# A change to a kernel

A Trainium2 kernel in raw Bass. Each change is traced through the code before it is run; then its result is given, and at the end why.

## The inputs

From the reference program:

~~~python
D_MODEL = 1024
BATCH = 1
SEQ = 1024
DEPTH = 1
DEC_BATCH = 8
DEC_SEQ = 1
PAST_LEN = 8192
PAGE_SIZE = 128
HEAD_DIM = 64
D_MIX = D_MODEL
SSD_HEADS = 8
SSD_D = SSD_HEADS * HEAD_DIM
SSD_GROUPS = 2
SSD_HEADS_PER_GROUP = SSD_HEADS // SSD_GROUPS
SSD_STATE = 128
SSD_CONV = 4
SSD_CONV_CH = SSD_D + 2 * SSD_GROUPS * SSD_STATE
SSD_CHUNK = 128
NSA_HEADS = 8
NSA_KV_HEADS = 2
NSA_GQA = NSA_HEADS // NSA_KV_HEADS
NSA_D = NSA_HEADS * HEAD_DIM
KV_D = NSA_KV_HEADS * HEAD_DIM
CMP_BLOCK = 64
CMP_HIDDEN = 128
SEL_BLOCK = 64
TOP_N = 16
WINDOW = 512
Q_BLOCK = 128
ROT_DIM = HEAD_DIM // 4
ROPE_THETA = 500000.0
N_EXPERTS = 64
TOP_K = 6
N_EXPERT_GROUPS = 8
TOPK_GROUPS = 4
D_EXPERT = 256
D_SHARED = 256
ROUTED_SCALE = 2.5
MOE_BLOCK = 128
DEEPNORM_ALPHA = (2.0 * DEPTH) ** 0.25
DEEPNORM_BETA = (8.0 * DEPTH) ** -0.25
LN_EPS = 1e-5
RMS_EPS = 1e-5
NEG = -1e30
FORCED_SCORE = 1e4
D_IN = sum(IN_SIZES)
kernel_name = 'hymba_ssd_nsa_moe_deepnorm_step'
~~~

The reference program's inputs, by name, type and shape:

~~~text
x_prompt: float32 [1, 1024, 1024]
x_sample: float32 [8, 1, 1024]
cache_kv_cmp: float32 [1, 640, 128, 2, 2, 64]
cache_kv_sel: float32 [1, 640, 128, 2, 2, 64]
page_table: int32 [8, 64]
cache_kv_win: float32 [1, 8, 512, 2, 2, 64]
state_ssm: float32 [1, 8, 8, 64, 128]
state_conv: float32 [1, 8, 3, 1024]
emb_ln_g: float32 [1024]
emb_ln_b: float32 [1024]
w_in: float32 [1, 1024, 2848]
conv_w: float32 [1, 4, 1024]
conv_b: float32 [1, 1024]
dt_bias: float32 [1, 8]
a_log: float32 [1, 8]
d_skip: float32 [1, 8]
ssd_norm_w: float32 [1, 512]
cmp_pe: float32 [1, 2, 64, 64]
cmp_w1: float32 [1, 2, 64, 64, 128]
cmp_b1: float32 [1, 2, 128]
cmp_w2: float32 [1, 2, 128, 64]
cmp_b2: float32 [1, 2, 64]
w_out: float32 [1, 1024, 1024]
ln1_g: float32 [1, 1024]
ln1_b: float32 [1, 1024]
router_w: float32 [1, 1024, 64]
router_bias: float32 [1, 64]
exp_w_gate: float32 [1, 64, 1024, 256]
exp_w_up: float32 [1, 64, 1024, 256]
exp_w_down: float32 [1, 64, 256, 1024]
sh_w_gate: float32 [1, 1024, 256]
sh_w_up: float32 [1, 1024, 256]
sh_w_down: float32 [1, 256, 1024]
ln2_g: float32 [1, 1024]
ln2_b: float32 [1, 1024]
~~~

## The kernel

This version passes the check below. Parts that the changes do not touch are left out, as marked.

~~~python
from contextlib import ExitStack
import numpy as np
import concourse.bass as bass
from concourse import mybir
F32 = mybir.dt.float32
I32 = mybir.dt.int32
U32 = mybir.dt.uint32
ALU = mybir.AluOpType
ACT = mybir.ActivationFunctionType
AX = mybir.AxisListType
P = 128
D = 1024
DC = D // P
SEQ = 1024
NT = SEQ // P
NS = 8
NTOK = SEQ + NS
PAST = 8192
PAGE = 128
# ... lines 20 to 24 left out
KV = 256
# ... lines 26 to 34 left out
def bcast(ap, shape):
    return ap.to_broadcast(shape)
# ... lines 37 to 47 left out
def project(nc, k, d):
    with ExitStack() as ctx:
# ... lines 50 to 80 left out
        hT_in_psum, hT_ready = sem("hT_in_psum"), sem("hT_ready")
# ... lines 82 to 90 left out
        def _(sp):
# ... lines 92 to 96 left out
            for n, (a, b) in enumerate(((C_KV, C_WG), (C_Q, C_KV), (C_WG, C_Z), (C_X, D_IN), (C_Z, C_X))):
# ... lines 98 to 217 left out
        def _(pe):
# ... lines 219 to 221 left out
            def tile(t, R):
                pe.wait_ge(xn_ready, t + 1)
                pe.wait_ge(heads_out, t + 1)
                for c in range(DC):
                    last = nc.tensor.transpose(pT[:, c // 4, (c % 4) * P:(c % 4) * P + R],
                                               xn[0:R, c * P:(c + 1) * P], k.ident[0:R, 0:R])
                last.then_inc(hT_in_psum, 1)
                pe.wait_ge(hT_ready, t + 1)
# ... lines 230 to 265 left out
            def side_by_side(streams, done):
                for c in range(DC):
                    for j, (out, c0, n) in enumerate(streams):
# ... lines 269 to 275 left out
            def sample_tile():
# ... lines 277 to 279 left out
                for c in range(DC):
                    last = nc.tensor.transpose(pT[:, c // 4, (c % 4) * P:(c % 4) * P + NS],
                                               xn[0:NS, c * P:(c + 1) * P], k.ident[0:NS, 0:NS])
                last.then_inc(hT_in_psum, 1)
                pe.wait_ge(hT_ready, t + 1)
# ... lines 285 to 294 left out
                for c in range(DC):
                    last = nc.tensor.transpose(pX[:, 0, c * NS:(c + 1) * NS], xbc_rows[:, c * P:(c + 1) * P], k.ident[0:NS, 0:NS])
                last.then_inc(xbc_turned, 1)
# ... lines 298 to 310 left out
        def _(act):
# ... lines 312 to 317 left out
            def tile(t, R, xbc_dst, first=False):
                act.wait_ge(hT_in_psum, t + 2)
                for i in range(2):
                    last = nc.scalar.copy(hT[:, i * 4:i * 4 + 4, 0:R],
                                          pT[:, i, :].rearrange("p (c r) -> p c r", r=P)[:, :, 0:R])
                last.then_inc(hT_ready, 1)
# ... lines 324 to 331 left out
                at = bass.ds(t * P, R)
                nc.scalar.copy(k.qT[:, :, at], pT[:, 0, :].rearrange("p (c r) -> p c r", r=P)[:, :, 0:R])
                turned = pT[:, 1, :].rearrange("p (c r) -> p c r", r=P)[:, :, 0:R]
                nc.scalar.activation(k.qrT[:, :, at], turned, ACT.Copy, scale=-SCALE)
                nc.scalar.copy(k.kselT[:, at], pKV[:, 0:R])
                nc.scalar.copy(k.kwinT[:, at], pKV[:, P:P + R]).then_inc(heads_out, 1)
# ... lines 338 to 345 left out
            for i in range(2):
                last = nc.scalar.copy(hT[:, i * 4:i * 4 + 4, 0:NS], pT[:, i, :].rearrange("p (c r) -> p c r", r=P)[:, :, 0:NS])
            last.then_inc(hT_ready, 1)
# ... lines 349 to 363 left out
            at = bass.ds(t * P, NS)
            nc.scalar.copy(k.qT[:, :, at], pT[:, 0, :].rearrange("p (c r) -> p c r", r=P)[:, :, 0:NS])
            nc.scalar.copy(k.qrT[:, :, at], pT[:, 1, :].rearrange("p (c r) -> p c r", r=P)[:, :, 0:NS])
            nc.scalar.copy(k.kselT[:, at], pKV[:, 0:NS])
            nc.scalar.copy(k.kwinT[:, at], pKV[:, P:P + NS]).then_inc(heads_out, 1)
# ... lines 369 to 383 left out
def load_prompt_pages(sp, k, d):
    at = SEQ // PAGE * KV
    sp.dma_start(k.prompt_pages[:, at:at + KV], d["pe_page"]).then_inc(k.prompt_loaded, 16)
# ... lines 387 to 398 left out
def ssd(nc, k, d):
    with ExitStack() as ctx:
# ... lines 401 to 433 left out
        pR = [ps(f"ssd_pR{i}", [P, 512]) for i in range(2)]
# ... lines 435 to 511 left out
        def _(v):
# ... lines 513 to 542 left out
            nc.vector.tensor_scalar(sp4[:], sp1[:], 0.0, None, ALU.is_equal)
# ... lines 544 to 639 left out
            bank = (pB, pR[0], pR[1], pS)
# ... lines 641 to 660 left out
        def _(act):
# ... lines 662 to 684 left out
            def exps(c):
                for h in range(8):
                    if h % 4 == 0:
                        act.wait_ge(r_done, 2 * c + h // 4 + 1)
                    ex = nc.scalar.activation(Em[:, h], pR[h // 4][:, (h % 4) * P:(h % 4 + 1) * P], ACT.Exp, bias=nac[:, c, h:h + 1])
# ... lines 690 to 717 left out
        def _(pe):
# ... lines 719 to 727 left out
            def decays(c):
                for half in range(2):
                    nc.tensor.matmul(pR[half][:].rearrange("p (a l) -> p a l", l=P), k.ident[:],
                                     bcast(mneg[:].rearrange("p (a l) -> p a l", a=1), [P, 4, P]), start=True, stop=False)
                    for h in range(4 * half, 4 * half + 4):
                        mm = nc.tensor.matmul(pR[half][:, (h % 4) * P:(h % 4 + 1) * P], bcast(pr[:, c, 1, h:h + 1], [P, P]),
# ... lines 734 to 801 left out
            bank = (pB, pR[0], pR[1], pS)
# ... lines 803 to 811 left out
GP = 32
# ... lines 813 to 817 left out
def compress(nc, k, d):
    with ExitStack() as ctx:
# ... lines 820 to 855 left out
        def load_pages(eng, b, h, x, share, loaded):
            for i in range(*share, PB):
                _, pages = nc.values_load_multi_w_load_instructions(
                    pt[0:1, bass.ds(b * NPAGE + (h * GP + i), PB)], engines=[eng.engine],
                    min_val=0, max_val=d["cache_kv_cmp"].shape[0] // PAGE - 1,
                    skip_runtime_bounds_check_because="a page table names pages of the pool")
                for n, page in enumerate(pages):
                    at = (i + n) * KV
                    eng.dma_start(X[x][:, at:at + KV],
                                  d["cache_kv_cmp"][bass.ds(page * PAGE, PAGE)]).then_inc(loaded[x], 16)
        @block.sync
        def _(sp):
# ... lines 868 to 873 left out
            def step(b, h, x, n, last):
# ... lines 875 to 878 left out
        def _(g):
# ... lines 880 to 882 left out
            def step(b, h, x, n, last):
# ... lines 884 to 893 left out
        def _(pe):
# ... lines 895 to 905 left out
            def layer2(b):
                pe.wait_ge(kv_copied, b + 1)
                for h in range(2):
                    pe.wait_ge(hid_ready[h], b + 2)
                    at = h * GP * 2
                    for g in range(2):
                        nc.tensor.matmul(pk[g * 64:g * 64 + 64, at:at + 2 * GP], w2[:, 0], hid[h][:, 0, g],
                                         start=True, stop=True)
                        mm = nc.tensor.matmul(pv[at:at + 2 * GP, g * 64:g * 64 + 64], hid[h][:, 1, g], w2[:, 1],
# ... lines 915 to 917 left out
            def step(b, h, x, n, last):
# ... lines 919 to 927 left out
        def _(act):
# ... lines 929 to 931 left out
            def silu(h, npages):
                for kv in range(2):
                    src = ph[h][:, kv * P:kv * P + 4 * npages].rearrange("f (gb h) -> f h gb", h=2)
                    nc.scalar.activation(hid[h][:, kv, :, 0:2 * npages], src, ACT.Silu, bias=b1p[:, kv:kv + 1])
                act.drain().then_inc(hid_ready[h], 1)
# ... lines 937 to 941 left out
            silu(1, NPP)
            load_pages(act, 1, 0, 2, ACT_PAGES, pages_loaded)
            def step(b, h, x, n, last):
                act.wait_ge(pages_used[x], n + 2)
                act.wait_ge(kv_in_psum, b + 1)
                silu(h, GP)
                with (act.If(last) if last is not None else ExitStack()):
# ... lines 949 to 971 left out
def attend(nc, k, d):
    with ExitStack() as ctx:
# ... lines 974 to 1018 left out
        through = {}
# ... lines 1020 to 1075 left out
        def _(pe):
# ... lines 1077 to 1104 left out
            def values(s):
# ... lines 1106 to 1142 left out
            for s in range(NP_ + 1):
# ... lines 1144 to 1149 left out
                if s:
                    values(s - 1)
# ... lines 1152 to 1155 left out
        def _(v):
# ... lines 1157 to 1172 left out
            def mask_and_max(s, gr):
                br, n = pairs[s][1], chunks(s) * P
                at = (s % 2) * 2 + gr
# ... lines 1176 to 1181 left out
                nc.vector.tensor_tensor_reduce(Sm[s % 2][gr][:, 0:n], pS[gr][:].rearrange("p a b -> p (a b)")[:, 0:n], mask,
                                               1.0, -NEG, ALU.add, ALU.min, nm[:, at:at + 1])
# ... lines 1184 to 1242 left out
        def _(act):
            def exp(s, gr):
                t, br, c = pairs[s]
                n = chunks(s) * P
                at = (s % 2) * 2 + gr
# ... lines 1248 to 1250 left out
                nc.scalar.activation(Sm[s % 2][gr][:, 0:n], Sm[s % 2][gr][:, 0:n], ACT.Exp, bias=nm[:, at:at + 1], scale=-1.0,
# ... lines 1252 to 1294 left out
def load_window(sp, k, d):
    for a in range(2):
        for gr in range(2):
            at = a * P + gr * HD
            sp.dma_start(k.window[:, a, gr, 0:QR], d["cache_kv_win"][:, :, at:at + HD].rearrange("b (j r) e -> (b j) r e", r=QR)
# ... lines 1300 to 1307 left out
def sample(nc, k, d):
    with ExitStack() as ctx:
# ... lines 1310 to 1340 left out
        pA, pB, pC, pD = (ps(f"smp_p{c}", [P, 512]) for c in "ABCD")
# ... lines 1342 to 1365 left out
        def _(sp):
            for n in range(4):
                for a in range(2):
                    at = a * P + (n // 2) * HD
                    sp.dma_start(selected[n][NJ - 1:P:NJ, a],
                                 bcast(d["kv_sel_sample"][:, at:at + HD].rearrange("b (r e) -> b r e", r=1), [NS, QR, HD])
# ... lines 1372 to 1392 left out
        def _(pe):
# ... lines 1394 to 1410 left out
            def scores(s):
# ... lines 1412 to 1420 left out
                if s < 2:
                    if s:
                        pe.wait_ge(o_copied, s)
                    mm = nc.tensor.matmul(pD[:, 256:384], q2[0:HD, gr, 0].rearrange("p x h c -> p (x h c)"), own_KT[:, gr],
                                          start=True, stop=True)
                mm.then_inc(scored, 1)
            def turn_p(s):
# ... lines 1428 to 1431 left out
                if s < 2:
                    mm = nc.tensor.transpose(pD[:, 384:512], Sm[s % 2][:, 8 * P:9 * P], k.ident[:])
                mm.then_inc(p_turned, 1)
            def values(s):
# ... lines 1436 to 1439 left out
                for i in range(8):
                    for part in range(4):
                        cols = slice(part * 32, part * 32 + 32)
                        mm = nc.tensor.matmul(pD[cols, 0:HD], PT[:, i, cols], values_of(s, i)[:, part // 2, part % 2],
                                              start=(i == 0), stop=(i == 7))
                    if i == 0 and s < 2:
                        nc.tensor.matmul(pD[0:32, 0:HD], own_PT[:, 0:32], k.window[:, 1, s, QR], start=False, stop=False)
# ... lines 1447 to 1459 left out
            for gr in range(2):
                for c in range(4):
                    mm = nc.tensor.transpose(pD[:, gr * 32 + c * 8:gr * 32 + c * 8 + 8],
# ... lines 1463 to 1474 left out
            for b in range(NS):
                for gr in range(2):
                    at = b * 8 + gr * 4
                    mm = nc.tensor.matmul(pA[0:64, at:at + 4], k.vc_s[:, b, gr], sPT[:, at:at + 4], start=True, stop=True)
# ... lines 1479 to 1486 left out
            values(0)
            scores(1)
            turn_p(1)
            values(1)
            turn_keys(2)
            scores(2)
            for s in range(2, NU):
# ... lines 1494 to 1498 left out
                values(s)
# ... lines 1500 to 1518 left out
        def _(act):
# ... lines 1520 to 1534 left out
            def copy_out(s):
                act.wait_ge(valued, s + 1)
                nc.scalar.copy(Oall[:, s], pD[:, 0:HD]).then_inc(o_copied, 1)
# ... lines 1538 to 1562 left out
        def _(v):
# ... lines 1564 to 1566 left out
            def mask_and_max(s):
# ... lines 1568 to 1573 left out
                if s < 2:
                    nc.vector.tensor_tensor_reduce(Sm[s % 2][:, 8 * P:9 * P], pD[:, 256:384], mask_own[:], 1.0, -NEG,
# ... lines 1576 to 1579 left out
            def copy_high(s):
                v.wait_ge(p_turned, s + 1)
                if s < 2:
                    nc.vector.tensor_copy(own_PT[:], pD[:, 384:512])
# ... lines 1584 to 1610 left out
            for h in range(2):
                for x in range(2):
                    part = slice(h * 64, h * 64 + 64)
                    nc.vector.tensor_scalar(q2[part, :, x, x, h], pD[part, 0:64].rearrange("p (g c) -> p g c", g=2), -SCALE, None,
# ... lines 1615 to 1641 left out
            for gr in range(2):
                v.drain()
                nc.vector.tensor_scalar(oh[:], iota[:], blk[:, gr:gr + 1], None, ALU.is_equal)
# ... lines 1645 to 1701 left out
            for br, src in enumerate((pA[0:8], pS[0:8, 1], pS[0:8, 0])):
# ... lines 1703 to 1709 left out
NE, TOPK, NGRP, KGRP = 64, 6, 8, 4
NBLK = (NTOK * TOPK + NE * (P - 1)) // P + 1
MIN_BLK = NTOK * TOPK // P
FE = 256
def alloc_routing(nc, ctx, k):
# ... lines 1715 to 1717 left out
    k.slot_w = sb("slot_weight", [P, NBLK])
    k.plan = sb("block_plan", [1, P], I32)
def route(nc, k, d):
    with ExitStack() as ctx:
# ... lines 1722 to 1726 left out
            k.sems.append(ctx.enter_context(nc.semaphore(name)))
            return k.sems[-1]
        wr = sb("router_sb", [P, DC, P])
        sgu, sd = sb("shared_gu", [P, DC, 2 * FE]), sb("shared_down", [P, 2, D])
        gain, bias, rbias = sb("ln1_g_sb", [P, D]), sb("ln1_b_sb", [P, D]), sb("router_bias_sb", [P, NE])
        mx, xr = sb("mix_tile", [P, D]), sb("res_tile", [P, D])
        xs = sb("x1_tiles", [P, NT + 1, D])
        acc = [sb(f"acc_tile{u}", [P, D]) for u in range(2)]
        mT, xT = sb("mixT", [P, DC, P]), sb("x1T", [P, NT + 1, DC, P])
        hs, eg, hT = ([sb(f"{n}{u}", shape) for u in range(2)] for n, shape in (("sh_h", [P, FE]), ("sh_e", [P, FE]), ("sh_hT", [P, 2, P])))
        stats, mv, rstd = sb("stats1", [P, 2, 6]), sb("mv1", [P, 2]), sb("rstd1", [P, 2])
        mhalf, eps = sb("mhalf1", [P, 1]), sb("eps1", [P, 1])
        sc_, bi = sb("scores", [P, NE]), sb("biased", [P, NE])
        g8, gs, gt, gi, gif = sb("grp_top", [P, 8, 8]), sb("grp_score", [P, 8]), sb("grp_sorted", [P, 8]), sb("grp_idx", [P, 8], U32), sb("grp_idx_f", [P, 8])
        gk, keep = sb("grp_oh", [P, 8, KGRP]), sb("grp_keep", [P, 8])
        et, ei, ef = sb("exp_top", [P, 8]), sb("exp_idx", [P, 8], U32), sb("exp_choice", [P, NT + 1, TOPK])
        io64, lt, thr = sb("iota64", [P, NE]), sb("mask_lt", [P, P]), sb("block_starts", [P, 16])
        oh, ohw = sb("choice_oh", [P, TOPK, NE]), sb("choice_prod", [P, TOPK, NE])
        ws = sb("w_sum", [P, 2])
        mask, pre, dst = sb("chosen", [P, NT + 1, NE]), sb("tokens_before", [P, NT + 1, NE]), sb("dest_all", [P, NT + 1, NE])
        cmp_, nbl, incl = sb("cnt_cmp", [P, NE, 16]), sb("n_blocks_e", [P, NE]), sb("blocks_incl", [P, NE])
        dstf = sb("dest_f", [P, NT + 1, TOPK])
        chosen_w = sb("choice_weight", [P, NT + 1, TOPK])
        blkf, slotf = sb("dest_block", [P, NT + 1, TOPK]), sb("dest_in_block", [P, NT + 1, TOPK])
        tokf = sb("tok_f", [P, NT + 1])
        in_block = [sb(f"block_oh{u}", [P, TOPK, 2, NBLK]) for u in range(2)]
        at_slot = [sb(f"slot_oh{u}", [P, TOPK, P]) for u in range(2)]
        vacant = sb("vacant", [P, NBLK])
        ip, ble, be = sb("iota_p", [P, 1]), sb("blk_cmp", [P, NE]), sb("blk_expert", [P, 1])
        half_counts = sb("half_counts", [1, NE])
        io128 = sb("slot_in_block", [P, P])
# ... lines 1758 to 1764 stand in the diff
            sem(n) for n in ("r_stats", "r_rstd", "x1_ready", "x1_in_psum", "x1T_ready", "router_done", "gu_done"))
        silu_ready, h_ready, h_in_psum, hT_ready, down_done, acc_ready, r_free = (
            sem(n) for n in ("sh_silu_ready", "sh_h_ready", "sh_h_in_psum", "sh_hT_ready", "sh_down_done", "acc_ready", "router_read"))
        dv, pp, choices_ready, placed = (sem(n) for n in ("d_steps", "p_steps", "choice_onehots", "placed"))
        scores_ready, x1_stored, sums_read = sem("scores_ready"), sem("x1_stored"), sem("mask_sums_read")
        acc_stored = [sem(f"acc_stored{u}") for u in range(2)]
        block = ctx.enter_context(nc.Block())
        rows_of = [P] * NT + [NS]
        def quarter(bank, j):
            return bank[32 * j:32 * j + NS, j // 2, (j % 2) * 256:(j % 2 + 1) * 256]
        def of_sample(j):
            return pT[32 * j:32 * j + NS, NT % 2, j * P:(j + 1) * P]
        @block.sync
        def _(sp):
            def load(t):
                R = rows_of[t]
                if t:
                    sp.wait_ge(mix_in_psum, t)
                sp.dma_start(mx[0:R], d["mix"][t * P:t * P + R]).then_inc(mix_loaded, 16)
                if t:
                    sp.wait_ge(in_used, t)
                sp.dma_start(xr[0:R], d["xres"][t * P:t * P + R]).then_inc(xr_loaded, 16)
            load(0)
            for dst_, src in ((gain, bcast(d["ln1_g"], [P, D])), (bias, bcast(d["ln1_b"], [P, D])),
                              (rbias, bcast(d["router_bias"], [P, NE])), (wr, d["router_w"].rearrange("(c p) n -> p c n", p=P)),
                              (sgu[:, :, 0:FE], d["sh_gate"].rearrange("(c p) n -> p c n", p=P)),
                              (sgu[:, :, FE:2 * FE], d["sh_up"].rearrange("(c p) n -> p c n", p=P)),
                              (sd, d["sh_down"].rearrange("(c p) n -> p c n", p=P)), (io64, d["iota"][:, 0:NE]), (io128, d["iota"]),
                              (lt, d["mask_lt"]), (thr, d["block_starts"]), (tokf, d["token_ids"]), (ip, d["iota_p"])):
                sp.dma_start(dst_[:] if not isinstance(dst_, bass.AP) else dst_, src).then_inc(consts, 16)
            for t, R in enumerate(rows_of):
# ... lines 1796 to 1799 left out
            for t, R in enumerate(rows_of):
# ... lines 1801 to 1819 left out
        def _(pe):
# ... lines 1821 to 1844 left out
                            mm = nc.tensor.matmul(pO[0:R, n], mT[:, c, 0:R], k.w_out[:, c, n * 512:(n + 1) * 512],
                                                  start=(c == 0), stop=(c == DC - 1))
                mm.then_inc(proj_done, 1)
            def turn_x1(t):
                R = rows_of[t]
                pe.wait_ge(x1_ready, t + 1)
                if t:
                    pe.wait_ge(x1T_ready, t)
                turn(pD, xs[0:R, t], R, x1_in_psum)
            def router(t):
                R = rows_of[t]
                pe.wait_ge(x1T_ready, t + 1)
                if t:
                    pe.wait_ge(scores_ready, t)
                for c in range(DC):
                    mm = nc.tensor.matmul(pR[0:R], xT[:, t, c, 0:R], wr[:, c], start=(c == 0), stop=(c == DC - 1))
                mm.then_inc(router_done, 1)
            def gate_up(t):
                R = rows_of[t]
                if t >= 2:
                    pe.wait_ge(h_ready, t - 1)
                for c in range(DC):
                    if t == NT:
                        for j in range(4):
                            mm = nc.tensor.matmul(of_sample(j), xT[:, t, c, 0:R], sgu[:, c, j * P:(j + 1) * P],
                                                  start=(c == 0), stop=(c == DC - 1))
                    else:
                        mm = nc.tensor.matmul(pT[0:R, t % 2], xT[:, t, c, 0:R], sgu[:, c], start=(c == 0), stop=(c == DC - 1))
                mm.then_inc(gu_done, 1)
            def turn_h(t):
                R = rows_of[t]
# ... lines 1876 to 1883 stand in the diff
            def down(t):
                R = rows_of[t]
# ... lines 1886 to 1891 stand in the diff
                            mm = nc.tensor.matmul(quarter(pO, j), hT[t % 2][:, c, 0:R], sd[:, c, j * 256:(j + 1) * 256],
                                                  start=(c == 0), stop=(c == 1))
                else:
                    for n in range(2):
                        for c in range(2):
                            mm = nc.tensor.matmul(pO[0:R, n], hT[t % 2][:, c, 0:R], sd[:, c, n * 512:(n + 1) * 512],
                                                  start=(c == 0), stop=(c == 1))
                mm.then_inc(down_done, 1)
            def place(t):
                R = rows_of[t]
                pe.wait_ge(choices_ready, t + 1)
                for c in range(TOPK):
                    mm = nc.tensor.matmul(pG[:, 0:2 * NBLK], at_slot[t % 2][0:R, c],
                                          in_block[t % 2][0:R, c].rearrange("p a n -> p (a n)"),
                                          start=(t == 0 and c == 0), stop=(t == NT and c == TOPK - 1))
                mm.then_inc(placed, 1)
            pe.wait_ge(k.w_out_loaded, 16)
            for a in range(NT + 3):
                if a <= NT:
                    turn_mix(a)
                if a == 2:
                    pe.wait_ge(consts, 16 * 13)
                if a >= 2:
                    router(a - 2)
                if a == NT + 1:
                    gate_up(0)
                if a <= NT:
# ... lines 1919 to 1926 stand in the diff
            for i, (a, b) in enumerate(((0, 512), (512, (NT + 1) * NE))):
# ... lines 1928 to 1967 stand in the diff
                for n in range(2):
                    last = nc.scalar.copy(dst[:, n * 4:n * 4 + 4, 0:R], src[:, n, :].rearrange("p (c r) -> p c r", r=P)[:, :, 0:R])
                act.drain().then_inc(done, 1)
            def silu(t):
                R = rows_of[t]
                act.wait_ge(gu_done, t + 1)
                if t >= 2:
                    act.wait_ge(h_ready, t - 1)
                if t == NT:
                    nc.scalar.activation(eg[t % 2][0:R, 0:P], of_sample(0), ACT.Silu)
                    nc.scalar.activation(eg[t % 2][0:R, P:FE], of_sample(1), ACT.Silu)
                    act.drain().then_inc(silu_ready, 1)
                else:
                    nc.scalar.activation(eg[t % 2][0:R], pT[0:R, t % 2, 0:FE], ACT.Silu).then_inc(silu_ready, 1)
            def hidden_turned(t):
                R = rows_of[t]
                act.wait_ge(h_in_psum, t + 1)
                if t >= 2:
# ... lines 1986 to 1991 stand in the diff
                        act.wait_ge(proj_done, a)
                    turned(mT, pT, rows_of[a], mixT_ready)
                if a >= 2:
                    t, R = a - 2, rows_of[a - 2]
                    act.wait_ge(router_done, t + 1)
                    if t:
                        act.wait_ge(r_free, t)
                    nc.scalar.activation(sc_[0:R], pR[0:R, 0:NE], ACT.Exp, scale=-1.0).then_inc(scores_ready, 1)
# ... lines 2000 to 2007 stand in the diff
                    silu(t + 3)
        @block.vector
        def _(v):
            v.memset(mask[:], 0.0)
            v.memset(ef[:], 0.0)
            v.memset(chosen_w[:], 0.0)
            v.wait_ge(consts, 16 * 13)
            v.drain()
            nc.vector.tensor_scalar(tokf[:], tokf[:], 1.0, None, ALU.add)
            v.drain()
            def e3(ap, shape):
                return bcast(ap, shape)
            def norm(t, R):
                v.wait_ge(proj_done, t + 1)
                v.wait_ge(xr_loaded, t * 16 + 16)
                x = xs[0:R, t]
                if t == NT:
                    for j in range(4):
                        nc.vector.tensor_copy(x[:, j * 256:(j + 1) * 256], quarter(pO, j))
                    v.drain()
                nc.vector.scalar_tensor_tensor(out=x, in0=xr[0:R], scalar=ALPHA,
                                               in1=x if t == NT else pO[0:R].rearrange("p a b -> p (a b)"),
                                               op0=ALU.mult, op1=ALU.add)
                v.drain().then_inc(in_used, 1)
                for i in range(2):
                    nc.vector.bn_stats(stats[0:R, i, :], x[:, i * 512:(i + 1) * 512])
                v.drain()
                nc.vector.bn_aggr(mv[0:R, :], stats[0:R])
                v.drain().then_inc(stats_ready, 1)
                nc.vector.scalar_tensor_tensor(out=x, in0=x, scalar=mv[0:R, 0:1], in1=gain[0:R, :], op0=ALU.subtract, op1=ALU.mult)
# ... lines 2038 to 2041 left out
            def product(t):
                R = rows_of[t]
                v.wait_ge(silu_ready, t + 1)
                if t >= 2:
                    v.wait_ge(h_in_psum, t - 1)
                if t == NT:
                    for j in range(2):
                        nc.vector.tensor_copy(hs[t % 2][0:R, j * P:(j + 1) * P], of_sample(2 + j))
                    v.drain()
                nc.vector.tensor_tensor(hs[t % 2][0:R], eg[t % 2][0:R], hs[t % 2][0:R] if t == NT else pT[0:R, t % 2, FE:2 * FE],
                                        ALU.mult)
                v.drain().then_inc(h_ready, 1)
            def add_shared(t):
                R = rows_of[t]
                v.wait_ge(down_done, t + 1)
                if t >= 2:
                    v.wait_ge(acc_stored[t % 2], 16 * (t // 2))
                a = acc[t % 2][0:R]
                if t == NT:
                    for j in range(4):
                        nc.vector.tensor_copy(a[:, j * 256:(j + 1) * 256], quarter(pO, j))
                    v.drain()
                nc.vector.scalar_tensor_tensor(out=a, in0=xs[0:R, t], scalar=ALPHA,
                                               in1=a if t == NT else pO[0:R].rearrange("p a b -> p (a b)"),
                                               op0=ALU.mult, op1=ALU.add)
                v.drain().then_inc(acc_ready, 1)
            def choose(t, R):
                v.wait_ge(scores_ready, t + 1)
# ... lines 2070 to 2086 left out
                nc.vector.tensor_tensor(gk[0:R], e3(io64[0:R, 0:8].rearrange("p (g a) -> p g a", a=1), [R, 8, KGRP]),
                                        e3(gif[0:R, 0:KGRP].rearrange("p (a j) -> p a j", a=1), [R, 8, KGRP]), ALU.is_equal)
                v.drain()
                nc.vector.tensor_reduce(keep[0:R], gk[0:R], AX.X, ALU.add)
                v.drain()
                b3 = bi[0:R].rearrange("p (g e) -> p g e", e=8)
                k3 = e3(keep[0:R].rearrange("p (g a) -> p g a", a=1), [R, 8, 8])
                nc.vector.tensor_tensor(b3, b3, k3, ALU.mult)
                nc.vector.tensor_scalar(gs[0:R], keep[0:R], 1.0, 1e30, ALU.subtract, ALU.mult)
                v.drain()
                nc.vector.tensor_tensor(b3, b3, e3(gs[0:R].rearrange("p (g a) -> p g a", a=1), [R, 8, 8]), ALU.add)
                v.drain()
                nc.vector.max(et[0:R], bi[0:R])
                v.drain()
                nc.vector.max_index(ei[0:R], et[0:R], bi[0:R])
                v.drain()
                efs = ef[0:R, bass.ds(t, 1)].rearrange("p a c -> p (a c)")
                nc.vector.tensor_copy(efs, ei[0:R, 0:TOPK])
                v.drain()
                i3 = e3(io64[0:R].rearrange("p (a e) -> p a e", a=1), [R, TOPK, NE])
                nc.vector.tensor_tensor(oh[0:R], i3, e3(ef[0:R, bass.ds(t, 1)].rearrange("p a c -> p c a"), [R, TOPK, NE]),
                                        ALU.is_equal)
                v.drain()
                nc.vector.tensor_reduce(mask[0:R, bass.ds(t, 1)].rearrange("p a e -> p (a e)"),
                                        oh[0:R].rearrange("p c e -> p e c"), AX.X, ALU.add)
                nc.vector.tensor_tensor(ohw[0:R], oh[0:R], e3(sc_[0:R].rearrange("p (a e) -> p a e", a=1), [R, TOPK, NE]), ALU.mult)
                v.drain().then_inc(r_free, 1)
                wt = chosen_w[0:R, bass.ds(t, 1)].rearrange("p a c -> p (a c)")
                nc.vector.tensor_reduce(wt, ohw[0:R], AX.X, ALU.add)
                v.drain()
                nc.vector.tensor_reduce(ws[0:R, 0:1], wt, AX.X, ALU.add)
                v.drain()
                nc.vector.reciprocal(ws[0:R, 1:2], ws[0:R, 0:1])
                v.drain()
# ... lines 2121 to 2132 stand in the diff
            d2 = dst[:].rearrange("p t e -> p (t e)")
            p2 = pre[:].rearrange("p t e -> p (t e)")
            nc.vector.tensor_copy(d2[:, 0:512], pD[:, 0])
            nc.vector.tensor_copy(d2[:, 512:TE], pD[:, 1, 0:TE - 512])
            v.memset(pre[:, 0], 0.0)
            v.drain()
            for t in range(NT):
                src = pO[:, 0, t * NE:(t + 1) * NE] if t < 8 else pO[:, 1, 0:NE]
                nc.vector.tensor_tensor(pre[:, t + 1], pre[:, t], src, ALU.add)
                v.drain()
# ... lines 2143 to 2148 stand in the diff
            nc.vector.tensor_reduce(nbl[:], cmp_[:], AX.X, ALU.add)
            v.drain()
            nc.vector.tensor_tensor_scan(incl[:], k.ones[:, 0:NE], nbl[:], 0.0, ALU.mult, ALU.add)
            v.drain()
            nc.vector.tensor_tensor(nbl[:], incl[:], nbl[:], ALU.subtract)
            nc.vector.tensor_scalar(ble[:], incl[:], ip[:, 0:1], None, ALU.is_le)
            v.drain()
            nc.vector.tensor_reduce(be[:], ble[:], AX.X, ALU.add)
            nc.vector.tensor_scalar(nbl[:], nbl[:], float(P), None, ALU.mult)
            v.drain()
            nc.vector.tensor_scalar(be[:], be[:], float(NE - 1), None, ALU.min)
# ... lines 2160 to 2166 stand in the diff
                v.drain()
                nc.vector.tensor_tensor(oh[:], oh[:], e3(dst[:, t].rearrange("p (a e) -> p a e", a=1), [P, TOPK, NE]), ALU.mult)
# ... lines 2169 to 2179 stand in the diff
            v.drain()
            nc.vector.tensor_scalar(blkf[:], blkf[:], 12582912.0, None, ALU.subtract)
            v.drain()
            nc.vector.scalar_tensor_tensor(out=slotf[:], in0=blkf[:], scalar=-float(P), in1=dstf[:], op0=ALU.mult, op1=ALU.add)
            v.drain()
# ... lines 2185 to 2200 stand in the diff
            nc.vector.tensor_scalar(half_counts[:, 0:NBLK // 2], io64[0:1, 0:NBLK // 2], 2.0, incl[0:1, NE - 1:NE], ALU.mult, ALU.is_lt)
            v.drain()
            nc.vector.tensor_reduce(ws[0:1, 0:1], half_counts[:, 0:NBLK // 2], AX.X, ALU.add)
            v.drain()
            nc.vector.tensor_tensor(ws[0:1, 1:2], incl[0:1, NE - 1:NE], ws[0:1, 0:1], ALU.subtract)
            v.drain()
            nc.vector.tensor_copy(k.plan[:, P - 3:P - 1], ws[0:1, 0:2])
            v.memset(k.toks[:, NBLK:P], 0)
            v.wait_ge(placed, NT + 1)
            nc.vector.tensor_copy(k.slot_w[:], pG[:, NBLK:2 * NBLK])
            nc.vector.tensor_scalar(vacant[:], pG[:, 0:NBLK], 0.0, None, ALU.is_equal)
            nc.vector.tensor_scalar(ip[:], ip[:], float(NTOK + 1), None, ALU.add)
            v.drain()
# ... lines 2214 to 2221 stand in the diff
        def sb(name, shape, dt=F32):
            return ctx.enter_context(nc.sbuf_tensor(name, shape, dt))
        def ps(name, shape):
            return ctx.enter_context(nc.psum_tensor(name, shape, F32))
        def sem(name):
            k.sems.append(ctx.enter_context(nc.semaphore(name)))
            return k.sems[-1]
        def two(make, name, *a):
            return [make(f"{name}{u}", *a) for u in range(2)]
        wg, wu, wd = two(sb, "e_gate", [P, DC, FE]), two(sb, "e_up", [P, DC, FE]), two(sb, "e_down", [P, 2, D])
        xg, xT = two(sb, "e_x", [P, D]), two(sb, "e_xT", [P, DC, P])
        gather_rows, add_rows = two(sb, "gather_rows", [P, 1], I32), two(sb, "add_rows", [P, 1], I32)
        sg, hid, hT = two(sb, "e_silu", [P, FE]), two(sb, "e_h", [P, FE]), two(sb, "e_hT", [P, 2, P])
        ysb = two(sb, "e_y", [P, 2, 512])
        pT = ps("e_pT", [P, 2, 512])
        pG, pY = two(ps, "e_pG", [P, 512]), two(ps, "e_pY", [P, 2, 512])
        gu_loaded, down_loaded, gathered = two(sem, "gu_loaded"), two(sem, "down_loaded"), two(sem, "x_gathered")
        y_added, ysb_free = sem("y_added"), sem("ysb_free")
        gather_staged, add_staged = sem("gather_rows_staged"), sem("add_rows_staged")
        gather_begun, add_begun = sem("gather_begun"), sem("add_begun")
        x_turned, xT_act, xT_dve, gu_done, silu_ready, h_ready, down_done, y_act, y_dve = (
            sem(n) for n in ("x_turned", "xT_act", "xT_dve", "e_gu_done", "e_silu_ready", "e_h_ready", "e_down_done", "y_act", "y_dve"))
        h_turned, hT_ready = sem("e_h_turned"), sem("e_hT_ready")
        gain, bias = sb("ln2_g_sb", [P, D]), sb("ln2_b_sb", [P, D])
        acc, out = sb("f_acc", [P, NT + 1, D]), sb("f_out", [P, NT + 1, D])
        stats, mv = sb("stats2", [P, 2, 2, 6]), sb("mv2", [P, NT + 1, 2])
        rstd, var, diag = sb("rstd2", [P, NT + 1]), sb("var_and_eps", [P, NT + 1]), sb("diag_rstd", [P, 4, P])
        total, spread = sb("f_sum", [P, NT + 1]), sb("f_sum_of_squares", [P, NT + 1])
        minus_mean, eps, mhalf = sb("minus_mean", [P, NT + 1]), sb("eps2", [P, 1]), sb("mhalf2", [P, 1])
        acc_loaded = [sem(f"f_acc_loaded{t}") for t in range(NT + 1)]
        ln_loaded, mv_by_act, mv_by_dve, rstd_ready, diag_ready, summed, out_by_act, out_by_dve, out_stored = (
# ... lines 2253 to 2262 left out
        def number_of_blocks(eng):
            return plan_entry(eng, P - 1, 1, NBLK)
        def plan_entry(eng, at, low, high):
            return eng.value_load(k.plan[0:1, at:at + 1], min_val=low, max_val=high)
        def pairs_of_blocks(eng, nb, body):
# ... lines 2268 to 2270 left out
            with eng.Fori(1, NBLK // 2 // GROUP) as group:
# ... lines 2272 to 2317 left out
        def _(g):
# ... lines 2319 to 2355 left out
            for t in norm_order:
                R = rows_of[t]
                if t in stats_by_act:
                    g.wait_ge(mv_by_act, stats_by_act.index(t) + 1)
                else:
                    g.wait_ge(mv_by_dve, stats_by_dve.index(t) + 1)
# ... lines 2362 to 2366 left out
        def _(pe):
# ... lines 2368 to 2377 left out
            def gate_up(n, i, u):
                pe.wait_ge(xT_act, n + 1)
                pe.wait_ge(xT_dve, n + 1)
                pe.wait_ge(gu_loaded[u], i * 32 + 32)
                for w, at in ((wg, 0), (wu, FE)):
                    for c in range(DC):
                        mm = nc.tensor.matmul(pG[u][:, at:at + FE], xT[u][:, c], w[u][:, c], start=(c == 0), stop=(c == DC - 1))
                mm.then_inc(gu_done, 1)
# ... lines 2386 to 2390 left out
            def down(n, i, u):
                pe.wait_ge(hT_ready, n + 1)
                pe.wait_ge(down_loaded[u], i * 16 + 16)
                for h in range(2):
                    for f in range(2):
                        mm = nc.tensor.matmul(pY[u][:, h], hT[u][:, f], wd[u][:, f, h * 512:(h + 1) * 512],
                                              start=(f == 0), stop=(f == 1))
                mm.then_inc(down_done, 1)
            turn(0, 0, 0)
            gate_up(0, 0, 0)
            turn(1, 0, 1)
            turn_hidden(0, 0)
            def pair(i, first):
                for u in range(2):
                    n = i * 2 + u
                    nxt = i + u
                    with pe.If(nb > n):
                        with pe.If(nb > n + 1):
                            gate_up(n + 1, nxt, 1 - u)
                        with pe.If(nb > n + 2):
                            turn(n + 2, i + 1, u)
                        down(n, i, u)
# ... lines 2413 to 2434 left out
        def _(act):
            nb = number_of_blocks(act)
            def silu(n, u):
                act.wait_ge(gu_done, n + 3)
                nc.scalar.activation(sg[u][:], pG[u][:, 0:FE], ACT.Silu).then_inc(silu_ready, 1)
            def hidden_turned(n, u):
                act.wait_ge(h_turned, n + 1)
                nc.scalar.copy(hT[u][:], pG[u][:, 0:FE].rearrange("p (f r) -> p f r", r=P)).then_inc(hT_ready, 1)
            x_half(act, nc.scalar.copy, xT_act, 0, 0, 0)
            silu(0, 0)
            x_half(act, nc.scalar.copy, xT_act, 0, 1, 1)
            hidden_turned(0, 0)
            def pair(i, first):
                for u in range(2):
                    n = i * 2 + u
                    with act.If(nb > n):
                        with act.If(nb > n + 1):
                            silu(n + 1, 1 - u)
# ... lines 2453 to 2471 left out
            def sum_out(n):
                t = by_pe[n]
                act.wait_ge(summed, n + 1)
                for h in range(2):
                    last = nc.scalar.copy(out[:, t, h * 512:(h + 1) * 512], sum_halves[n][h])
                last.then_inc(out_by_act, 1)
# ... lines 2478 to 2487 left out
        def _(v):
# ... lines 2489 to 2517 left out
            def centre(t):
                R = rows_of[t]
                if t in stats_by_act:
                    v.wait_ge(mv_by_act, stats_by_act.index(t) + 1)
# ... lines 2522 to 2525 left out
            def to_pe(n):
                t = by_pe[n]
                centre(t)
                v.wait_ge(rstd_ready, norm_order.index(t) + 1)
                nc.vector.tensor_scalar(diag[:, n], k.ident[:], rstd[:, t:t + 1], None, ALU.mult)
                v.drain().then_inc(diag_ready, 1)
            def scale_and_shift(t):
                R = rows_of[t]
                centre(t)
                v.wait_ge(rstd_ready, norm_order.index(t) + 1)
# ... lines 2536 to 2684 left out
~~~

## The check

Each version is built for the chip and then run in the instruction-level simulator with its race detector on. The run must end, and the outputs must be finite and agree with the reference within bounds. A version can fail by a data race, a semaphore race, a deadlock, NaN or inf, wrong values, a read of memory that it has not written, or a refusal by the build. The simulator fills memory that was never written with NaN and refuses most reads of bytes that still belong to an earlier tile. The race detector takes semaphore waits and drains, with what follows from them, as order. Queue order serves between TensorE's matmuls and transposes, except in the row-tile case below; on another engine it does not order a compute instruction's write after an earlier compute instruction's read, whatever the distance. It also counts as data races, when nothing orders them, two engines on one PSUM bank and 32-partition quadrant, reads included; two matmuls from different row tiles of one tiling mode into one bank and quadrant; and two Pool instructions in which different Q7 cores both read or both write the same 16 partitions, the cores being counted from each operand's start partition. A wait on an engine's compute instruction covers its earlier compute instructions. Most reads of SBUF or PSUM bytes last written under another tensor's name are refused, padding included.

## Change 1, to the kernel above

~~~diff
--- before.py
+++ after.py
@@ -1758,7 +1758,7 @@
         pT = ps("r_pT", [P, 2, 512])
         pO, pD = ps("r_pO", [P, 2, 512]), ps("r_pD", [P, 2, 512])
         pRH, pG = ps("r_pRH", [P, 512]), ps("r_pG", [P, 512])
-        pR, pH = pRH[:, 0:P], pD[:, 0, 0:2 * P]
+        pR, pH = pRH[:, 0:P], pRH[:, P:3 * P]
         consts, mix_loaded, xr_loaded, mix_in_psum, mixT_ready, proj_done, in_used = (
             sem(n) for n in ("r_consts", "mix_loaded", "xr_loaded", "mix_in_psum", "mixT_ready", "proj_done", "in_used"))
         stats_ready, rstd_ready, x1_ready, x1_in_psum, x1T_ready, router_done, gu_done = (
@@ -1876,8 +1876,6 @@
                 pe.wait_ge(h_ready, t + 1)
                 if t:
                     pe.wait_ge(hT_ready, t)
-                else:
-                    pe.wait_ge(sums_read, 1)
                 for c in range(2):
                     mm = nc.tensor.transpose(pH[:, c * P:c * P + R], hs[t % 2][0:R, c * P:(c + 1) * P], k.ident[0:R, 0:R])
                 mm.then_inc(h_in_psum, 1)
@@ -1886,6 +1884,8 @@
                 pe.wait_ge(hT_ready, t + 1)
                 if t:
                     pe.wait_ge(acc_ready, t)
+                else:
+                    pe.wait_ge(sums_read, 1)
                 if t == NT:
                     for c in range(2):
                         for j in range(4):
@@ -1919,8 +1919,9 @@
                     project_mix(a)
                 if 1 <= a <= NT + 1:
                     turn_x1(a - 1)
-                if a == NT + 1:
-                    gate_up(1)
+            gate_up(1)
+            gate_up(2)
+            turn_h(0)
             pe.wait_ge(dv, 1)
             pe.wait_ge(in_used, NT + 1)
             m2 = mask[:].rearrange("p t e -> p (t e)")
@@ -1928,40 +1929,41 @@
                 nc.tensor.matmul(pD[:, i, 0:b - a], lt[:], m2[:, a:b], start=True, stop=True)
                 mm = nc.tensor.matmul(pO[:, i, 0:b - a], k.ones[:], m2[:, a:b], start=True, stop=True)
             mm.then_inc(pp, 1)
-            gate_up(2)
-            turn_h(0)
             gate_up(3)
+            turn_h(1)
             down(0)
+            gate_up(4)
+            turn_h(2)
             pe.wait_ge(dv, 2)
             pe.wait_ge(scores_ready, NT + 1)
             nc.tensor.transpose(pR[0:1], be[:], k.ident[:]).then_inc(pp, 1)
-            turn_h(1)
-            gate_up(4)
             down(1)
-            turn_h(2)
             gate_up(5)
+            turn_h(3)
             down(2)
+            gate_up(6)
+            turn_h(4)
+            down(3)
             place(0)
-            turn_h(3)
-            gate_up(6)
+            gate_up(7)
+            turn_h(5)
             place(1)
+            down(4)
+            gate_up(8)
+            turn_h(6)
             place(2)
-            down(3)
+            down(5)
             place(3)
-            turn_h(4)
-            gate_up(7)
+            turn_h(7)
+            down(6)
             place(4)
             place(5)
-            down(4)
+            turn_h(8)
+            down(7)
             place(6)
-            turn_h(5)
-            gate_up(8)
+            down(8)
             place(7)
             place(8)
-            down(5)
-            for t in range(6, NT + 1):
-                turn_h(t)
-                down(t)
         @block.scalar
         def _(act):
             def turned(dst, src, R, done):
@@ -1986,6 +1988,8 @@
                     act.wait_ge(down_done, t - 1)
                 nc.scalar.copy(hT[t % 2][:, :, 0:R], pH.rearrange("p (c r) -> p c r", r=P)[:, :, 0:R]).then_inc(hT_ready, 1)
             for a in range(NT + 3):
+                if a == NT + 2:
+                    silu(0)
                 if a <= NT:
                     act.wait_ge(mix_in_psum, a + 1)
                     if a:
@@ -2000,8 +2004,8 @@
                 if 1 <= a <= NT + 1:
                     act.wait_ge(x1_in_psum, a)
                     turned(xT[:, a - 1], pD, rows_of[a - 1], x1T_ready)
-            for t in range(3):
-                silu(t)
+            silu(1)
+            silu(2)
             for t in range(NT + 1):
                 hidden_turned(t)
                 if t + 3 <= NT:
@@ -2121,12 +2125,13 @@
                 nc.vector.tensor_scalar(wt, wt, ws[0:R, 1:2], 2.5, ALU.mult, ALU.mult)
                 v.drain()
             for a in range(NT + 3):
+                if a == NT + 2:
+                    product(0)
                 if a >= 2:
                     choose(a - 2, rows_of[a - 2])
                 if a <= NT:
                     norm(a, rows_of[a])
             v.drain().then_inc(dv, 1)
-            product(0)
             product(1)
             v.wait_ge(pp, 1)
             TE = (NT + 1) * NE
@@ -2143,6 +2148,7 @@
             nc.vector.tensor_tensor(d2, d2, p2, ALU.add)
             nc.vector.tensor_tensor(ble[:], pre[:, NT], pO[:, 1, 0:NE], ALU.add)
             v.drain().then_inc(sums_read, 1)
+            product(2)
             nc.vector.tensor_tensor(cmp_[:], e3(ble[:].rearrange("p (e a) -> p e a", a=1), [P, NE, 16]),
                                     e3(thr[:].rearrange("p (a j) -> p a j", a=1), [P, NE, 16]), ALU.is_gt)
             v.drain()
@@ -2160,7 +2166,8 @@
             v.drain().then_inc(dv, 1)
             nc.vector.tensor_tensor(dst[:], dst[:], e3(nbl[:].rearrange("p (a e) -> p a e", a=1), [P, NT + 1, NE]), ALU.add)
             v.drain()
-            product(2)
+            product(3)
+            add_shared(0)
             for t in range(NT + 1):
                 nc.vector.tensor_tensor(oh[:], e3(io64[:].rearrange("p (a e) -> p a e", a=1), [P, TOPK, NE]),
                                         e3(ef[:, t].rearrange("p (c a) -> p c a", a=1), [P, TOPK, NE]), ALU.is_equal)
@@ -2169,11 +2176,13 @@
                 v.drain()
                 nc.vector.tensor_reduce(dstf[:, t], oh[:], AX.X, ALU.add)
                 v.drain()
+                if t == 2:
+                    product(4)
                 if t == 4:
-                    product(3)
-                    add_shared(0)
-            product(4)
-            add_shared(1)
+                    add_shared(1)
+                if t == 6:
+                    product(5)
+            add_shared(2)
             nc.vector.tensor_scalar(blkf[:], dstf[:], 1.0 / P, (P - 1) / (2.0 * P), ALU.mult, ALU.subtract)
             v.drain()
             nc.vector.tensor_scalar(blkf[:], blkf[:], 12582912.0, None, ALU.add)
@@ -2185,16 +2194,26 @@
             for t, R in enumerate(rows_of):
                 if t >= 2:
                     v.wait_ge(placed, t - 1)
-                for c in range(TOPK):
-                    nc.vector.tensor_scalar(at_slot[t % 2][0:R, c], io128[0:R], slotf[0:R, t, c:c + 1], None, ALU.is_equal)
-                    for a, value in enumerate((tokf[0:R, t:t + 1], chosen_w[0:R, t, c:c + 1])):
-                        last = nc.vector.tensor_scalar(in_block[t % 2][0:R, c, a], io128[0:R, 0:NBLK], blkf[0:R, t, c:c + 1],
-                                                       value, ALU.is_equal, ALU.mult)
-                last.then_inc(choices_ready, 1)
-                if t in (1, 4, 6, 8):
-                    n = (1, 4, 6, 8).index(t)
-                    product(n + 5)
-                    add_shared(n + 2)
+                at, of = at_slot[t % 2][0:R], in_block[t % 2][0:R]
+                def by_choice(values, n):
+                    return bcast(values[0:R, t].rearrange("p (c a) -> p c a", a=1), [R, TOPK, n])
+                def numbers(n):
+                    return bcast(io128[0:R, 0:n].rearrange("p (a n) -> p a n", a=1), [R, TOPK, n])
+                nc.vector.tensor_tensor(of[:, :, 1], numbers(NBLK), by_choice(blkf, NBLK), ALU.is_equal)
+                nc.vector.tensor_tensor(at, numbers(P), by_choice(slotf, P), ALU.is_equal)
+                v.drain()
+                nc.vector.tensor_scalar(of[:, :, 0], of[:, :, 1], tokf[0:R, t:t + 1], None, ALU.mult)
+                v.drain()
+                nc.vector.tensor_tensor(of[:, :, 1], of[:, :, 1], by_choice(chosen_w, NBLK), ALU.mult)
+                v.drain().then_inc(choices_ready, 1)
+                if t <= 2:
+                    product(t + 6)
+                    add_shared(t + 3)
+                if t == 4:
+                    add_shared(6)
+                if t == 6:
+                    add_shared(7)
+            add_shared(8)
             v.wait_ge(pp, 2)
             nc.vector.tensor_copy(k.plan[:, 0:NBLK], pR[0:1, 0:NBLK])
             nc.vector.tensor_copy(k.plan[:, P - 1:P], incl[0:1, NE - 1:NE])
@@ -2214,8 +2233,6 @@
             nc.vector.tensor_scalar(vacant[:], vacant[:], ip[:, 0:1], -1.0, ALU.mult, ALU.add)
             v.drain()
             nc.vector.tensor_tensor(k.toks[:, 0:NBLK], vacant[:], pG[:, 0:NBLK], ALU.add)
-            for t in range(6, NT + 1):
-                add_shared(t)
 GROUP = 8
 def experts(nc, k, d):
     with ExitStack() as ctx:
~~~

### Trace

1. Hunks in order.
 - pH moves from bank 0 of `pD` to columns 128:384 of bank `pRH`, which already holds pR in columns 0:128.
 - `turn_h(0)` loses `pe.wait_ge(sums_read, 1)`, and `down(0)` gains it.
 - PE loop: `gate_up(1)` leaves the loop; `gate_up(1)`, `gate_up(2)`, `turn_h(0)` now stand before `pe.wait_ge(dv, 1)`.
 - PE tail: the gate_up/turn_h/down/place order is rewritten; `turn_h(2)` now precedes the transpose of `be` into pR.
 - ACT: `silu(0)` moves into the loop at a = 10, before that trip's exp; `silu(1)`, `silu(2)` follow the loop.
 - DVE: `product(0)` moves into a = 10, before `choose(8)`; later product and add_shared calls move.
 - DVE: one-hots become wide tensor_tensor ops with drains; the trailing add_shared loop goes.

2. The new PSUM layout. pRH is [P, 512] fp32, exactly one 2 KiB bank. pR takes bytes 0:512, pH bytes 512:1536, so the bytes are disjoint. The bank is shared, however. The Trainium skill's PSUM page says two engines on one bank and 32-partition quadrant at once collide even at disjoint columns, and that guarding must be by bank × quadrant. Every pRH access must therefore be ordered across engines.
 - PE: router, turn_h, transpose of `be`.
 - ACT: `activation(sc_[0:R], pR[0:R, 0:NE], ACT.Exp...)` and the hT copy from pH.
 - DVE: `tensor_copy(k.plan[:, 0:NBLK], pR[0:1, 0:NBLK])`.

3. Do the bits of an accumulation suffer? router(8) ends its group with stop before turn_h(0) issues, and transposes accumulate nothing. Clearing bits leaves data, so pR values survive later turn_h writes. Closed by the disjoint columns.

4. Is exp(8) ordered before turn_h(0)? NT = 8, so the loops run a = 0..10.
 - PE at a = 10: `router(8)` waits x1T_ready ≥ 9 and scores_ready ≥ 8, and raises router_done to 9.
 - PE next: `gate_up(1)` has no wait; `gate_up(2)` waits h_ready ≥ 1; `turn_h(0)` waits h_ready ≥ 1, and the `if t:` wait is skipped.
 - ACT at a = 10: `silu(0)` waits gu_done ≥ 1 (gate_up(0) ran at a = 9) and raises silu_ready to 1. Then exp(8) waits router_done ≥ 9 and r_free ≥ 8, and raises scores_ready to 9.
 - DVE at a = 9: choose(7) raises r_free to 8. At a = 10: product(0) waits silu_ready ≥ 1, drains, raises h_ready to 1; only then does choose(8) wait scores_ready ≥ 9.

5. The path that releases turn_h(0) is silu(0) → silu_ready 1 → product(0) → h_ready 1. exp(8) sits after silu(0) on ACT, so a wait on silu's increment does not cover it. choose(8), which does cover exp(8), comes after product(0) on DVE. The wait `pe.wait_ge(scores_ready, NT + 1)` stands much later, before the transpose of `be`, and `pe.wait_ge(dv, 1)` is after turn_h(0).

6. Do the two accesses share a quadrant? exp(8) has R = rows_of[8] = 8, so it reads partitions 0:8, quadrant 0, bank pRH. turn_h(0) has R = 128 and writes `pH[:, c*P:c*P+R]`, partitions 0:128 of the same bank. ACT read and PE write, same bank × quadrant, no ordering edge in either direction. Router(8) precedes turn_h(0) on PE, which gives no order for the reader. This is a data race, a PSUM bank conflict.

7. Could an unprinted line close it? turn_h, gate_up, router, silu and product are printed with their waits; the PE lines between the loop and `pe.wait_ge(dv, 1)` are printed in full. Nothing remains to carry scores_ready 9 to PE before turn_h(0).

8. A second pRH question: the transpose of `be`. PE runs turn_h(2), waits dv ≥ 2 and scores_ready ≥ 9, then writes pR[0:1]. ACT hidden_turned(2) waits h_in_psum ≥ 3 and reads pH, all partitions. PE waits hT_ready ≥ 3 only in turn_h(3), after the transpose. dv 2 comes from DVE after product(2), which waits h_in_psum 1 and silu_ready 3, neither covering hidden_turned(2). This pair is unordered too.

9. The DVE read of pR at the end: add_shared(8) waits down_done ≥ 9, down(8) waits hT_ready ≥ 9, which follows every turn_h and hT copy; pp ≥ 2 covers the write. Ordered.

10. pO and pD: the mask matmuls write pO after in_used ≥ 9. down(0) writes pO after sums_read ≥ 1, which follows a drain after the DVE reads of pO. pD is now only turn_x1 and mask sums; router(8) waited x1T_ready 9, so ACT's reads are done. Clean.

11. Deadlock check.
 - First trips: gate_up(2) needs product(0), which needs only silu(0); product(1) needs gate_up(1); product(2) needs h_in_psum 1. All are available.
 - Middle: down(3) needs acc_ready 3, from add_shared(2) after product(5), which needs silu(5), behind hidden_turned(2) with down_done ≥ 1. gate_up(5) precedes down(3).
 - product(6) needs gate_up(6) and turn_h(4), both before place(0).
 - Last: add_shared(8) needs down(8), after place(6), whose choices come at t = 6; t = 8 needs placed 7, from place(6). No cycle appears.

12. New one-hot operands: of[:, :, 1] is written, drained, read into of[:, :, 0], drained, then multiplied in place. Shapes are [R, 6, NBLK] and [R, 6, 128]; all operands are SBUF from partition 0. Reuse of a buffer waits `placed, t - 1`. The inputs tokf, chosen_w, blkf and slotf all have earlier DVE writers.

13. Ranking: the exp(8) against turn_h(0) pair is met first and is unordered by the happens-before relation whatever the timing; the `be` transpose against hidden_turned(2) comes later. No deadlock or illegal operand was found before them. The forecast is a PSUM bank data race between PE and ACT on pRH.

Verdict before the run: it fails with a data race (chance of passing: 4 in 100).

### Result

The version failed with a data race.

~~~text
PsumBankConflict: PSUM bank conflict (core 0): PE WRITE(r_pRH) and the earlier Activation READ(r_pRH) both use PSUM bank 6, partitions 0-31, and nothing orders them: the earlier instruction is Activation instruction #772 and engine PE is only synchronized with Activation instructions through #771.
Prior Instruction I-12843 : ACT Activation wait:S[router_read]>=8 out=[dt.float32@scores_set:[[64, 8], [1, 64]]] in=[dt.float32@r_pRH_set:[[512, 8], [1, 64]], 0, -1, 0] func=ActivationFunctionType.Exp  update:S[scores_ready]++1
Current Instruction I-12492 :  PE Matmult wait:S[sh_h_ready]>=1 out=[dt.float32@r_pRH_set+128:[[512, 128], [1, 128]]] in=[dt.float32@ident_set:[[128, 128], [1, 128]], dt.float32@sh_h0_set:[[256, 128], [1, 128]]] start_tensor_calc=True stop_tensor_calc=True is_transpose=True tile_size=(128, 128) tile_position=(0, 0) 
~~~

## Trying a fix

Steps 4 to 6 found this: Activation #772 is exp(8), reading eight partitions of `r_pRH`; the PE write at offset 128 is `turn_h(0)`, released by `sh_h_ready` 1 alone. PE needs `scores_ready` 9 there, and `hT_ready` 3 before the `be` transpose, step 8's pair.

~~~diff
--- before.py
+++ after.py
@@ -1922,4 +1922,5 @@
             gate_up(1)
             gate_up(2)
+            pe.wait_ge(scores_ready, NT + 1)
             turn_h(0)
             pe.wait_ge(dv, 1)
@@ -1936,5 +1937,5 @@
             turn_h(2)
             pe.wait_ge(dv, 2)
-            pe.wait_ge(scores_ready, NT + 1)
+            pe.wait_ge(hT_ready, 3)
             nc.tensor.transpose(pR[0:1], be[:], k.ident[:]).then_inc(pp, 1)
             down(1)
~~~

Count 9 of `scores_ready` covers exp(8), which needs only router(8), already issued, and r_free 8 from `choose(7)`. Count 3 of `hT_ready` covers `hidden_turned(2)`, which needs `turn_h(2)` and `down(0)`; both stand before the new wait, and its `silu(4)` needs `gate_up(4)` and `product(2)`. Neither wait closes a cycle, and the moved wait still covers the later transpose. What remains is a fault in the rewritten one-hots or in left-out lines that the race hid. Chance of passing: 88 in 100.

The patched version passed the check.

The run confirms the two waits together in the simulator; the patched version was not run on a chip. The patch cures both races and keeps the shared bank. It gives up the overlap of `turn_h(0)` with exp(8), and of the `be` transpose with `hidden_turned(2)`. No run tested the second wait alone.

## Why change 1 failed

The rule is the Trainium skill's, on its PSUM page: engines must be kept apart by bank × quadrant, not by address. Before the change pH lay in `pD`, so `turn_h(0)` did not touch the bank of pR, and `sums_read` gated it there. The page also says that a chip raises an error and colliding reads mostly return wrong data. Whether these two overlap in time on a chip is not run.

The trace in hindsight. The forecast was right, by the true cause; steps 4 to 6 decided it.

Step 8 is false where it says PE waits `hT_ready` ≥ 3 "only in turn_h(3)": `down(2)` also waits `hT_ready` ≥ 3 through `t + 1`. Both come after the transpose of `be`, so its race stands. The failing run stopped at the first pair, so that second race is not run. The patched version does not have it, since it waits for `hT_ready` 3 first. That version keeps the order of calls that the trace followed, and its pass settles the deadlock and one-hot doubts for the simulator.

To carry over. When a PSUM region moves into a bank that another engine also uses, check every pair of accesses by different engines to one bank and quadrant, reads against reads included. The later access must wait, directly or through other waits, for an increment on the earlier access itself or on something ordered after it; an increment that stands before it on its queue does not cover it.
